# A change to a kernel

A Trainium2 kernel in Tile. Each change is traced through the code before it is run; then its result is given, and at the end why.

## The inputs

From the reference program:

~~~python
D_MODEL = 2048
BATCH = 1
SEQ = 512
DEPTH = 1
CHUNK = 64
EPS = 1e-6
HG_HEADS = 8
HG_KDIM = 128
HG_VDIM = 128
HG_KW = HG_HEADS * HG_KDIM
HG_VW = HG_HEADS * HG_VDIM
AT_HEADS = 8
AT_HDIM = 128
AT_W = AT_HEADS * AT_HDIM
BAND_CHUNKS = 9
REL_CLIP = 128
MIX_WIDTH = HG_VW + AT_W
IN_SPLITS = (HG_KW, HG_KW, HG_VW, HG_VW, AT_W, AT_W, AT_W)
IN_COLS = sum(IN_SPLITS)
D_FF = 5632
CONV_W = 3
kernel_name = "hybrid_hgrn2_chunkattn_convffn"
_drawn_inputs = setup_inputs
def setup_inputs(seed: int = 0) -> dict:
    key = jax.random.key(seed)
    ks = jax.random.split(key, 16)
    f32 = jnp.float32
    nrm = lambda k, shape, s: jax.random.normal(k, shape, f32) * s
    return {
        "x": nrm(ks[0], (BATCH, SEQ, D_MODEL), 1.0),
        "g_mix": 1.0 + nrm(ks[1], (DEPTH, D_MODEL), 0.02),
        "w_in": nrm(ks[2], (DEPTH, D_MODEL, IN_COLS), D_MODEL ** -0.5),
        "hg_lb": nrm(ks[3], (DEPTH + 1, HG_KW), 1.0),
        "hg_out_gain": 1.0 + nrm(ks[4], (DEPTH, HG_VW), 0.02),
        "q_gain": 1.0 + nrm(ks[5], (DEPTH, AT_HDIM), 0.02),
        "k_gain": 1.0 + nrm(ks[6], (DEPTH, AT_HDIM), 0.02),
        "rel_bias": nrm(ks[7], (DEPTH, AT_HEADS, 2 * REL_CLIP + 1), 0.1),
        "at_out_gain": 1.0 + nrm(ks[8], (DEPTH, AT_W), 0.02),
        "w_out": nrm(ks[9], (DEPTH, MIX_WIDTH, D_MODEL), MIX_WIDTH ** -0.5),
        "g_ffn": 1.0 + nrm(ks[10], (DEPTH, D_MODEL), 0.02),
        "w_up": nrm(ks[11], (DEPTH, D_MODEL, 2 * D_FF), D_MODEL ** -0.5),
        "conv_w": nrm(ks[12], (DEPTH, CONV_W, 2 * D_FF), CONV_W ** -0.5),
        "conv_b": nrm(ks[13], (DEPTH, 2 * D_FF), 0.02),
        "w_down": nrm(ks[14], (DEPTH, D_FF, D_MODEL), D_FF ** -0.5),
    }
def setup_inputs(seed=0):
    import zlib
    import numpy as np
    out = dict(_drawn_inputs(seed))
    spreads = {}
    factors = {'hg_out_gain': 84.957,
     'q_gain': 4.198,
     'k_gain': 4.667,
     'at_out_gain': 52.764,
     'g_ffn': 13.192,
     'conv_b': 12.95,
     'rel_bias': 3.009}
    for name, (base, spread) in spreads.items():
        noise = np.random.default_rng([zlib.crc32(name.encode()), seed]).standard_normal(out[name].shape)
        drawn = base * np.exp(spread * noise) if base else spread * noise
        out[name] = __import__('jax').numpy.asarray(drawn.astype(out[name].dtype))
    for name, factor in factors.items():
        out[name] = (out[name] * factor).astype(out[name].dtype)
    return out
~~~

## The kernel

This version passes the check below. Parts that the changes do not touch are left out, as marked.

~~~python
from contextlib import ExitStack
import concourse.bass as bass
import concourse.tile as tile
from concourse import mybir
from concourse.masks import make_identity
from concourse._compat import with_exitstack
F32 = mybir.dt.float32
F32R = mybir.dt.float32r
U8 = mybir.dt.uint8
AF = mybir.ActivationFunctionType
ALU = mybir.AluOpType
PSUM = bass.MemoryType.PSUM
P = 128
T = 512
KT = 16
NH = 8
NT = 4
EPS = 1e-6
NPAIR_FF = 44
N_WARM = 12
NGRP = 11
LEVELS = (64, 32, 16)
MASKED = ((16, 0, 16), (4, 0, 4), (8, 0, 4), (8, 4, 8), (2, 0, 2))
NM = 64 * len(MASKED)
EW = 639
NEG = -3.0e38
C_GMIX = 0
C_GFFN = C_GMIX + 16
C_LB0 = C_GFFN + 16
C_LB1 = C_LB0 + 8
C_HGAIN = C_LB1 + 8
C_ATGAIN = C_HGAIN + 8
C_QG = C_ATGAIN + 8
C_KG = C_QG + 1
C_CB = C_KG + 1
C_CW = C_CB + 88
NC = C_CW + 3 * 88
@with_exitstack
def block_kernel(ctx: ExitStack, tc: tile.TileContext, xT, wst, cols, bias_t, masks, yT):
    nc = tc.nc
    nc.scalar.preload_act_table_set("natural_log_exp_and_others")
    cst = ctx.enter_context(tc.tile_pool(name="cst", bufs=1))
    wp = ctx.enter_context(tc.tile_pool(name="wp", bufs=3))
    actp = ctx.enter_context(tc.tile_pool(name="actp", bufs=48))
    vop = ctx.enter_context(tc.tile_pool(name="vop", bufs=18))
    wkp = ctx.enter_context(tc.tile_pool(name="wkp", bufs=11))
    mvp = ctx.enter_context(tc.tile_pool(name="mvp", bufs=1))
    smp = ctx.enter_context(tc.tile_pool(name="smp", bufs=8))
    ps_mm = ctx.enter_context(tc.tile_pool(name="ps_mm", bufs=4, space=PSUM))
    ps_mx = ctx.enter_context(tc.tile_pool(name="ps_mx", bufs=4, space=PSUM))
    cnt = [0]
    def nm(s):
        cnt[0] += 1
        return f"{s}{cnt[0]}"
    def act_t():
        return actp.tile([P, T], F32R, tag="act", name=nm("act"))
    def vo_t():
        return vop.tile([P, T], F32, tag="vo", name=nm("vo"))
    def wk_t():
        return wkp.tile([P, T], F32, tag="wk", name=nm("wk"))
    def sm_t():
        return smp.tile([P, 8], F32, tag="sm", name=nm("sm"))
    def mm_t():
        return ps_mm.tile([P, T], F32, tag="mm", name=nm("mm"))
    def mx_t():
        return ps_mx.tile([P, T], F32, tag="mx", name=nm("mx"))
    V = nc.vector
    A = nc.scalar
    G = nc.gpsimd
    PE = nc.tensor
    def c3(ap, n):
        return ap.rearrange("p (a b) -> p a b", a=n)
    n_w = wst.shape[0]
    wstate = {"prep": 0, "use": 0}
    wq = []
    LOOK = 2
    def prep_w(n=1):
        i = wstate["prep"]
        if i >= n_w:
            return
        wstate["prep"] += 1
        raw = wp.tile([P, 1024], F32, tag="raw", name=nm("raw"))
        w = 1024 // n
        for j in range(n):
            nc.sync.dma_start(out=raw[:, j * w:(j + 1) * w], in_=wst[i][:, j * w:(j + 1) * w])
        hi = wp.tile([P, 1024], F32R, tag="whi", name=nm("whi"))
        lo = wp.tile([P, 1024], F32R, tag="wlo", name=nm("wlo"))
        for j in range(n):
            c = slice(j * w, (j + 1) * w)
            A.copy(out=hi[:, c], in_=raw[:, c])
        for j in range(n):
            c = slice(j * w, (j + 1) * w)
            V.tensor_tensor(out=lo[:, c], in0=raw[:, c], in1=hi[:, c].bitcast(F32), op=ALU.subtract)
        wq.append((hi, lo))
    def next_w():
        while len(wq) < 1 + LOOK and wstate["prep"] < n_w:
            prep_w()
        return wq.pop(0)
    def mm3(ps, sh, sl, mh, ml, start, stop):
        PE.matmul(ps, lhsT=sh, rhs=mh, start=start, stop=False)
        PE.matmul(ps, lhsT=sh, rhs=ml, start=False, stop=False)
        PE.matmul(ps, lhsT=sl, rhs=mh, start=False, stop=stop)
    colt = cst.tile([P, NC], F32, name="colt")
    gmx = cst.tile([P, KT], F32, name="gmx")
    xr = [vo_t() for _ in range(KT)]
    xh, xl = [], []
    def split_scaled(src, gcol, between=None):
        h = act_t()
        l = act_t()
        A.activation(h, src, AF.Copy, scale=gcol)
        if between:
            between()
        V.scalar_tensor_tensor(out=l, in0=src, scalar=gcol, in1=h.bitcast(F32), op0=ALU.mult, op1=ALU.subtract)
        return h, l
    def x_part(kt, between=None):
        h, l = split_scaled(xr[kt], gmx[:, kt:kt + 1], between)
        xh.append(h)
        xl.append(l)
    warm = cst.tile([P, P], F32, name="warm")
    V.memset(warm, 0.0)
    psw = mm_t()
    for i in range(N_WARM):
        PE.matmul(psw[:, 0:P], lhsT=warm, rhs=warm, start=True, stop=True)
    nc.sync.dma_start(out=gmx, in_=cols[:, C_GMIX:C_GMIX + KT])
    nc.sync.dma_start(out=xr[0], in_=xT[0])
    x_part(0, lambda: prep_w(2))
    nc.sync.dma_start(out=xr[1], in_=xT[1])
    x_part(1)
    for j in range(1, 3):
        nc.sync.dma_start(out=xr[2 * j], in_=xT[2 * j])
        prep_w()
        nc.sync.dma_start(out=xr[2 * j + 1], in_=xT[2 * j + 1])
    def col(i):
        return colt[:, i:i + 1]
    mask_t = cst.tile([P, NM], U8, name="mask_t")
    mask_eo = cst.tile([P, P], F32, name="mask_eo")
    kcol = cst.tile([P, 1], F32, name="kcol")
    def load_constants():
        nc.sync.dma_start(out=colt, in_=cols)
        mask_f = wk_t()
        nc.sync.dma_start(out=mask_f[:, :NM], in_=masks[:, :NM])
        V.tensor_copy(out=mask_t, in_=mask_f[:, :NM])
        nc.sync.dma_start(out=mask_eo, in_=masks[:, NM:])
        V.scalar_tensor_tensor(out=kcol, in0=col(C_QG), scalar=float(P) ** -0.5, in1=col(C_KG), op0=ALU.mult, op1=ALU.mult)
    ident = cst.tile([P, P], F32, name="ident")
    make_identity(nc, ident)
    one = cst.tile([P, 1], F32, name="one")
    V.memset(one, 1.0)
    epst = cst.tile([P, 1], F32, name="epst")
    V.memset(epst, EPS)
    on2048 = cst.tile([P, P], F32, name="on2048")
    G.memset(on2048, 1.0 / 2048)
    on1024 = cst.tile([P, P], F32, name="on1024")
    G.memset(on1024, 1.0 / 1024)
    on128 = cst.tile([P, P], F32, name="on128")
    G.memset(on128, 1.0 / 128)
    on1r = cst.tile([P, P], F32R, name="on1r")
    V.tensor_copy(out=on1r, in_=one.broadcast_to([P, P]))
    on128r = cst.tile([P, P], F32R, name="on128r")
    V.tensor_copy(out=on128r, in_=on128)
    rmask = cst.tile([P, T], F32, name="rmask")
    G.memset(rmask, 1.0)
    G.memset(c3(rmask, NT)[:, :, 0:1], 0.0)
    def rstd(r, ms):
        A.activation(r, ms, AF.Ln, bias=epst)
        A.activation(r, r, AF.Exp, scale=-0.5)
        t = wk_t()[:, :r.shape[1]]
        V.scalar_tensor_tensor(out=t, in0=ms, scalar=EPS, in1=r, op0=ALU.add, op1=ALU.mult)
        V.scalar_tensor_tensor(out=t, in0=t, scalar=-0.5, in1=r, op0=ALU.mult, op1=ALU.mult)
        V.scalar_tensor_tensor(out=r, in0=t, scalar=1.5, in1=r, op0=ALU.add, op1=ALU.mult)
    def wkr_t():
        return wkp.tile([P, T], F32R, tag="wk", name=nm("wkr"))
    def split_wk(src):
        h = wkr_t()
        l = wkr_t()
        A.copy(out=h, in_=src)
        V.tensor_tensor(out=l, in0=src, in1=h.bitcast(F32), op=ALU.subtract)
        return h, l
    def head_mean(ps, parts):
        PE.matmul(ps, lhsT=on128r, rhs=parts[0], start=True, stop=False)
        PE.matmul(ps, lhsT=on128r, rhs=parts[1], start=False, stop=True)
    lba = cst.tile([P, 8], F32, name="lba")
    lbb = cst.tile([P, 8], F32, name="lbb")
    lbd = cst.tile([P, 8], F32, name="lbd")
    def lower_bounds():
        l0 = colt[:, C_LB0:C_LB0 + 8]
        l1 = colt[:, C_LB1:C_LB1 + 8]
        m = sm_t()
        e0 = sm_t()
        e1 = sm_t()
        V.tensor_tensor(out=m, in0=l0, in1=l1, op=ALU.max)
        V.tensor_tensor(out=lba, in0=l0, in1=m, op=ALU.subtract)
        V.tensor_tensor(out=lbb, in0=l1, in1=m, op=ALU.subtract)
        A.activation(e0, lba, AF.Exp)
        A.activation(e1, lbb, AF.Exp)
        V.tensor_tensor(out=e0, in0=e0, in1=e1, op=ALU.add)
        A.activation(e0, e0, AF.Ln)
        V.tensor_tensor(out=lba, in0=lba, in1=e0, op=ALU.subtract)
        V.tensor_tensor(out=lbb, in0=lbb, in1=e0, op=ALU.subtract)
        V.tensor_tensor(out=lbd, in0=lbb, in1=lba, op=ALU.subtract)
    ssq = vo_t()
    R1 = cst.tile([P, T], F32, name="R1")
    r1c = cst.tile([P, NT], F32, name="r1c")
    def split(src):
        h = act_t()
        l = act_t()
        A.copy(out=h, in_=src)
        V.tensor_tensor(out=l, in0=src, in1=h.bitcast(F32), op=ALU.subtract)
        return h, l
    def sq_add(acc, src, first):
        if first:
            A.activation(acc, src, AF.Square)
        else:
            t = wk_t()
            A.activation(t, src, AF.Square)
            G.tensor_tensor(out=acc, in0=acc, in1=t, op=ALU.add)
    def finish_r1():
        ps = mm_t()
        PE.matmul(ps, lhsT=on2048, rhs=ssq, start=True, stop=True)
        ps2 = mm_t()
        for i in range(NT):
            PE.matmul(ps2[:, i:i + 1], lhsT=ssq[:, i * P:(i + 1) * P], rhs=on2048[:, 0:1], start=True, stop=True)
        rstd(r1c, ps2[:, 0:NT])
        rstd(R1, ps)
    gens = []
    def tick():
        for g in list(gens):
            try:
                next(g)
            except StopIteration:
                gens.remove(g)
    def drain():
        while gens:
            tick()
    def v_gemm(first=False):
        ps = [mx_t() if first else mm_t() for _ in range(NT)]
        for j in range(8):
            if first:
                if j >= 3:
                    nc.sync.dma_start(out=xr[2 * j], in_=xT[2 * j])
                    nc.sync.dma_start(out=xr[2 * j + 1], in_=xT[2 * j + 1])
                if j:
                    x_part(2 * j)
                    x_part(2 * j + 1)
            wh, wl = next_w()
            if j < 7:
                for k2 in range(2):
                    kt = 2 * j + k2
                    cs = slice(k2 * T, (k2 + 1) * T)
                    for i in range(NT):
                        ts_ = slice(i * P, (i + 1) * P)
                        mm3(ps[i], xh[kt][:, ts_], xl[kt][:, ts_], wh[:, cs], wl[:, cs], kt == 0, False)
                    if first:
                        sq_add(ssq, xr[kt], kt == 0)
                    tick()
            else:
                if first:
                    load_constants()
                    sq_add(ssq, xr[14], False)
                    sq_add(ssq, xr[15], False)
                for i in range(NT):
# ... lines 262 to 269 left out
    def v_evict(ps):
        out = []
        for i in range(NT):
            v = vo_t()
            if i % 2 == 0:
                V.tensor_scalar(out=v, in0=ps[i], scalar1=r1c[:, i:i + 1], scalar2=None, op0=ALU.mult)
            else:
                A.activation(v, ps[i], AF.Copy, scale=r1c[:, i:i + 1])
            out.append(v)
        return out
    def proj():
        ps = mm_t()
        for j in range(2):
            wh, wl = next_w()
            for k in range(8):
                kt = 8 * j + k
                cs = slice(k * P, (k + 1) * P)
                mm3(ps, wh[:, cs], wl[:, cs], xh[kt], xl[kt], kt == 0, kt == KT - 1)
                if k % 4 == 3:
                    tick()
        return ps
    def evict_r1(ps, alloc):
        x = alloc()
        V.tensor_tensor(out=x, in0=ps, in1=R1, op=ALU.mult)
        return x
    def log_sigmoid(x):
        t = wk_t()
        A.activation(t, x, AF.Abs)
        A.activation(t, t, AF.Exp, scale=-1.0)
        A.activation(t, t, AF.Ln, bias=one)
        V.scalar_tensor_tensor(out=t, in0=x, scalar=0.0, in1=t, op0=ALU.min, op1=ALU.subtract)
        return t
    def silu_in_place(x):
        s = log_sigmoid(x)
        A.activation(s, s, AF.Exp)
        G.tensor_tensor(out=x, in0=x, in1=s, op=ALU.mult)
    mixh, mixl = [None] * 16, [None] * 16
    def hg_mixer(h, vt, psf, psq, psg):
        hs = slice((h % 4) * P, (h % 4 + 1) * P)
# ... lines 309 to 312 left out
        ls = log_sigmoid(xf)
        V.tensor_tensor(out=xf, in0=ls, in1=xf, op=ALU.subtract)
        A.activation(xf, xf, AF.Exp, bias=bcol)
        k = xf
        yield
        V.tensor_scalar(out=ls, in0=ls, scalar1=dcol, scalar2=None, op0=ALU.add)
        t = wk_t()
        A.activation(t, ls, AF.Abs)
        A.activation(t, t, AF.Exp, scale=-1.0)
        A.activation(t, t, AF.Ln, bias=one)
        V.tensor_scalar(out=ls, in0=ls, scalar1=0.0, scalar2=acol, op0=ALU.max, op1=ALU.add)
        V.tensor_tensor(out=ls, in0=ls, in1=t, op=ALU.add)
# ... lines 325 to 328 left out
        yield
        def two(ap):
            return ap.rearrange("p (n two) -> p n two", two=2)
        k1 = wk_t()
# ... lines 333 to 336 left out
        A.copy(out=two(k1)[:, :, 1], in_=two(k)[:, :, 1])
# ... lines 338 to 340 left out
        V.tensor_tensor(out=u3, in0=b5[:, :, :, 2:4], in1=b5[:, :, :, 1:2].broadcast_to([P, NT, 32, 2]), op=ALU.subtract)
        A.activation(m3[:, :, 0:64], m3[:, :, 0:64], AF.Exp)
        V.tensor_tensor(out=u3, in0=u3, in1=q5[:, :, :, 2:4], op=ALU.mult)
        V.tensor_copy(out=m3[:, :, 64:P], in_=c3(q, NT)[:, :, 1:P:2])
# ... lines 345 to 347 left out
        A.copy(out=evp[:, 0:256], in_=ev)
        V.tensor_tensor(out=evp[:, 256:], in0=ev, in1=evp[:, 0:256].bitcast(F32), op=ALU.subtract)
# ... lines 350 to 353 left out
        V.tensor_tensor(out=kd3[:, 0:3], in0=b3[:, 0:3], in1=b3[:, 0:3, P - 1:P].broadcast_to([P, 3, P]), op=ALU.subtract)
# ... lines 355 to 359 left out
        def level_prep(hl):
            nb = T // (2 * hl)
            d = wk_t()
            d3, bb = d.rearrange("p (n h) -> p n h", n=nb), b.rearrange("p (n h) -> p n h", n=nb)
            V.tensor_tensor(out=d3, in0=bb, in1=bb[:, :, hl - 1:hl].broadcast_to([P, nb, 2 * hl]), op=ALU.subtract)
            d4, k4, q4 = [a.rearrange("p (n two h) -> p n two h", two=2, h=hl) for a in (d, k, q)]
            A.activation(d4[:, :, 0, :], d4[:, :, 0, :], AF.Exp, scale=-1.0)
            A.activation(d4[:, :, 1, :], d4[:, :, 1, :], AF.Exp)
            G.tensor_tensor(out=d4[:, :, 0, :], in0=d4[:, :, 0, :], in1=k4[:, :, 0, :], op=ALU.mult)
            V.tensor_tensor(out=d4[:, :, 1, :], in0=d4[:, :, 1, :], in1=q4[:, :, 1, :], op=ALU.mult)
            return d
# ... lines 371 to 373 left out
        at = wk_t()
        at3 = c3(at, NT)
        def place(mi, ps, p0, n):
            hl = MASKED[mi][0]
            mk = mask_t[:, mi * 64:(mi + 1) * 64].rearrange("p (n h) -> p n h", h=hl)
            for p in range(n):
                V.copy_predicated(at3[:, p0 + p].rearrange("p (n two h) -> p n two h", two=2, h=hl)[:, :, 1, :],
                                  mk, ps[:, p].rearrange("p (n h) -> p n h", h=hl))
# ... lines 382 to 384 left out
        V.tensor_tensor(out=at3[:, :, 0:P:2], in0=c3(pse[:, 0:256], NT),
                        in1=mask_eo[:, 0:64].unsqueeze(1).broadcast_to([P, NT, 64]), op=ALU.mult)
# ... lines 387 to 389 left out
        V.tensor_tensor(out=at3[:, :, 1:P:2], in0=psd[:, :, 64:P],
                        in1=mask_eo[:, 64:P].unsqueeze(1).broadcast_to([P, NT, 64]), op=ALU.mult)
# ... lines 392 to 396 left out
        V.tensor_copy(out=kn[:, 0:3 * P], in_=pskt[:, 0:3 * P])
        yield
        psl = None
        S = wk_t()
        for li, hl in enumerate(LEVELS):
            if li + 1 < len(LEVELS):
                dn = level_prep(LEVELS[li + 1])
            else:
# ... lines 405 to 410 left out
                m48 = mvp.tile([P, NT, 192], F32, tag="mv", name=nm("mv"))
# ... lines 412 to 456 left out
        for half in range(2):
# ... lines 458 to 475 left out
        psm = mx_t()
# ... lines 477 to 479 left out
        V.scalar_tensor_tensor(out=r, in0=pso, scalar=col(C_HGAIN + h), in1=r, op0=ALU.mult, op1=ALU.mult)
# ... lines 481 to 483 left out
    ssa = cst.tile([P, T], F32, name="ssa")
    def at_bias(h):
        bt = wk_t()
        nc.gpsimd.dma_start(out=bt, in_=bias_t[h])
        G.memset(bt[0:64, 448:512], NEG)
        return bt
    def at_mixer(h, vt, psq, psk, bt):
        hs = slice((h % 4) * P, (h % 4 + 1) * P)
        qh = evict_r1(psq, wk_t)
        kh = evict_r1(psk, wk_t)
        parts = []
# ... lines 495 to 517 left out
        def vor_t():
            return vop.tile([P, T], F32R, tag="vo", name=nm("vor"))
# ... lines 520 to 524 left out
        def scores(i):
# ... lines 526 to 530 left out
            else:
                mm3(pss[:, :n], qhi[:, c], qlo[:, c], khi[:, :n], klo[:, :n], True, True)
            s = wk_t()
            sm = sm_t()
            V.tensor_tensor(out=s[:, :n], in0=pss[:, :n], in1=bt[:, T - n:], op=ALU.add)
            V.tensor_reduce(out=sm[:, 0:1], in_=s[:, :n], axis=mybir.AxisListType.X, op=ALU.max, negate=True)
            A.activation(s[:, :n], s[:, :n], AF.Exp, bias=sm[:, 0:1], accum_out=sm[:, 1:2])
            V.reciprocal(out=sm[:, 2:3], in_=sm[:, 1:2])
            V.tensor_scalar(out=s[:, :n], in0=s[:, :n], scalar1=sm[:, 2:3], scalar2=None, op0=ALU.mult)
            return s
        def transposes(i, s):
            psp = mx_t()
            for j in range(i + 1):
                PE.transpose(out=psp[:, j * P:(j + 1) * P], in_=s[:, j * P:(j + 1) * P], identity=ident)
            for j in range(i + 1):
                src = psp[:, j * P:(j + 1) * P]
                if j == 3:
                    V.tensor_copy(out=pt3[:, 0:P], in_=src)
                else:
                    c = slice((i - j) * P, (i - j + 1) * P)
                    A.copy(out=pth[j][:, c], in_=src)
                    V.tensor_tensor(out=ptl[j][:, c], in0=src, in1=pth[j][:, c].bitcast(F32), op=ALU.subtract)
        ss = []
        for i in range(NT + 2):
            if i < NT:
                ss.append(scores(i))
            if i >= 2:
                transposes(i - 2, ss[i - 2])
            yield
        pso = mx_t()
        for j in range(3):
            c, n = slice(j * P, (j + 1) * P), T - j * P
            mm3(pso[:, j * P:], vhi[:, c], vlo[:, c], pth[j][:, :n], ptl[j][:, :n], j == 0, False)
        PE.matmul(pso[:, 3 * P:], lhsT=vt[3][:, hs], rhs=pt3[:, 0:P], start=False, stop=True)
        o = vo_t()
        A.activation(o, pso, AF.Copy, scale=col(C_ATGAIN + h))
        sq_add(ssa, pso, h == 0)
        oat[h] = o
    for blk in range(2):
        psv = v_gemm(first=(blk == 0))
        if blk:
            vt = v_evict(psv)
        for h in range(4 * blk, 4 * blk + 4):
# ... lines 574 to 578 left out
            pq = proj()
            pg = proj()
            g = hg_mixer(h, vt, pf, pq, pg)
            next(g)
            gens.append(g)
    for blk in range(2):
        vt = v_evict(v_gemm())
        for h in range(4 * blk, 4 * blk + 4):
# ... lines 587 to 590 left out
            next(g)
            gens.append(g)
    acc = [None] * KT
    def load_acc(c):
        if c < KT:
            acc[c] = vo_t()
            nc.gpsimd.dma_start(out=acc[c], in_=xT[c])
    def out_half(half, after):
        for c in range(KT):
            if half == 0:
                load_acc(c)
            wh, wl = next_w()
            ps = mm_t()
            for k in range(8):
                cs = slice(k * P, (k + 1) * P)
                m = half * 8 + k
                mm3(ps, wh[:, cs], wl[:, cs], mixh[m], mixl[m], k == 0, k == 7)
                if k == 3:
                    tick()
            tick()
            after(c, ps)
    def after_hg(c, ps):
        V.tensor_tensor(out=acc[c], in0=ps, in1=acc[c], op=ALU.add)
        if not gens:
            idle[0] += 1
            if idle[0] > 1:
                at_finish()
    idle = [0]
    def at_finish():
        if mixh[8] is None:
            psm = mx_t()
            PE.matmul(psm, lhsT=on1024, rhs=ssa, start=True, stop=True)
            r = wk_t()
            rstd(r, psm)
            for h in range(NH):
                V.tensor_tensor(out=oat[h], in0=oat[h], in1=r, op=ALU.mult)
                mixh[8 + h], mixl[8 + h] = split(oat[h])
    out_half(0, after_hg)
    drain()
    at_finish()
    hh, hl_ = [None] * KT, [None] * KT
    ss2 = ssa
    def after_at(c, ps):
        V.tensor_tensor(out=acc[c], in0=ps, in1=acc[c], op=ALU.add)
        hh[c], hl_[c] = split_scaled(acc[c], col(C_GFFN + c))
        sq_add(ss2, acc[c], c == 0)
    out_half(1, after_at)
    R2 = R1
    def finish_r2():
        psm = mx_t()
        PE.matmul(psm, lhsT=on2048, rhs=ss2, start=True, stop=True)
        rstd(R2, psm)
    def conv(ps, ct):
        u = wk_t()
        y = wk_t()
        V.tensor_tensor(out=u, in0=ps, in1=R2, op=ALU.mult)
        w = C_CW + 3 * ct
        A.activation(y, u, AF.Identity, bias=col(C_CB + ct), scale=col(w + 2))
        V.scalar_tensor_tensor(out=y[:, 1:], in0=u[:, :T - 1], scalar=col(w + 1), in1=y[:, 1:], op0=ALU.mult, op1=ALU.add)
        V.scalar_tensor_tensor(out=y[:, 2:], in0=u[:, :T - 2], scalar=col(w), in1=y[:, 2:], op0=ALU.mult, op1=ALU.add)
        return y
    def up_tile(first):
        ps = mm_t()
        for j in range(2):
            wh, wl = next_w()
            for k in range(8):
                kt = 8 * j + k
                cs = slice(k * P, (k + 1) * P)
                mm3(ps, wh[:, cs], wl[:, cs], hh[kt], hl_[kt], kt == 0, kt == KT - 1)
        if first:
            finish_r2()
        return ps
    def up_group(g):
        out = []
        for j in range(4 * g, 4 * g + 4):
            pa = up_tile(j == 0)
            ya = conv(pa, j)
            pg = up_tile(False)
            yg = conv(pg, NPAIR_FF + j)
            A.activation(yg, yg, AF.Silu)
            V.tensor_tensor(out=ya, in0=ya, in1=yg, op=ALU.mult)
            out.append(split(ya))
        return out
    def down_group(g, m):
        for c2 in range(8):
            wh, wl = next_w()
            for cc in range(2):
                c = 2 * c2 + cc
                parts = [slice(0, T)] if g < NGRP - 1 or c < KT - 1 else [slice(0, 256), slice(256, T)]
                pss = []
                for t in parts:
                    ps = mx_t()
                    pss.append(ps)
                    for k in range(4):
                        cs = slice((cc * 4 + k) * P, (cc * 4 + k + 1) * P)
                        mm3(ps[:, t], wh[:, cs], wl[:, cs], m[k][0][:, t], m[k][1][:, t], k == 0, k == 3)
                if g < NGRP - 1:
                    V.tensor_tensor(out=acc[c], in0=ps, in1=acc[c], op=ALU.add)
                    continue
                eng = nc.gpsimd if c < KT - 3 else nc.sync
                for t, ps in zip(parts, pss):
                    V.tensor_tensor(out=acc[c][:, t], in0=ps[:, t], in1=acc[c][:, t], op=ALU.add)
                    eng.dma_start(out=yT[c][:, t], in_=acc[c][:, t])
    prev = up_group(0)
    for g in range(1, NGRP):
        cur = up_group(g)
        down_group(g - 1, prev)
        prev = cur
    down_group(NGRP - 1, prev)
def _level_masks(np):
    m = np.zeros((P, len(MASKED) + 2, 64), np.float32)
    for li, (h, s0, s1) in enumerate(MASKED):
        up = [t for t in range(P) if (t // h) % 2 == 1]
        for i, t in enumerate(up):
            b = t // (2 * h)
            m[b * 2 * h + s0:b * 2 * h + s1, li, i] = 1
    for i in range(64):
        m[2 * i, -2, i] = 1
        m[2 * i:2 * i + 2, -1, i] = 1
    return m.reshape(P, NM + P)
def _tiles_ct(np, w):
    K, C = w.shape
    return w.reshape(2, 8, P, C // P, P).transpose(3, 0, 2, 1, 4).reshape(C // P, 2, P, 1024)
def _weight_stream(np, w_in, w_out, w_up, w_down):
    ct = _tiles_ct(np, w_in)
    hq, hf, hi, hg, aq, ak, av = [8 * i for i in range(7)]
    st = np.empty((408, P, 1024), np.float32)
    n = 0
    def put(a):
        nonlocal n
        a = a.reshape(-1, P, 1024)
        st[n:n + a.shape[0]] = a
        n += a.shape[0]
    def vblk(c0):
        w = w_in[:, c0:c0 + 512].reshape(8, 2, P, 512).transpose(0, 2, 1, 3)
        put(w)
    for blk in range(2):
        vblk(2048 + 512 * blk)
        for h in range(4 * blk, 4 * blk + 4):
            for s in (hf, hq, hg):
                put(ct[s + h])
    for blk in range(2):
        vblk(6144 + 512 * blk)
        for h in range(4 * blk, 4 * blk + 4):
            for s in (aq, ak):
                put(ct[s + h])
    for half in range(2):
        w = w_out[1024 * half:1024 * (half + 1)]
        put(w.reshape(8, P, 16, P).transpose(2, 1, 0, 3))
    cu = _tiles_ct(np, w_up)
    def up(g):
        for j in range(4 * g, 4 * g + 4):
            put(cu[j])
            put(cu[NPAIR_FF + j])
    def down(g):
        w = w_down[512 * g:512 * (g + 1)]
        put(w.reshape(4, P, 8, 2, P).transpose(2, 1, 3, 0, 4))
    up(0)
    for g in range(1, NGRP):
        up(g)
        down(g - 1)
    down(NGRP - 1)
    assert n == 408
    return st
def _colsT(np, a, n):
    return a.reshape(n, P).T
def kernel(x, g_mix, w_in, hg_lb, hg_out_gain, q_gain, k_gain, rel_bias, at_out_gain, w_out, g_ffn,
           w_up, conv_w, conv_b, w_down):
    import numpy as np
    import concourse.bacc as bacc
    from concourse.bass_utils import run_bass_kernel_spmd
    f = lambda a: np.asarray(a)
    x, g_mix, w_in, hg_lb, hg_out_gain, q_gain, k_gain, rel_bias, at_out_gain, w_out, g_ffn, w_up, conv_w, conv_b, w_down = map(
        f, (x, g_mix, w_in, hg_lb, hg_out_gain, q_gain, k_gain, rel_bias, at_out_gain, w_out, g_ffn, w_up, conv_w, conv_b, w_down))
    cols = np.empty((P, NC), np.float32)
    cols[:, C_GMIX:C_GMIX + 16] = _colsT(np, g_mix[0], 16)
    cols[:, C_GFFN:C_GFFN + 16] = _colsT(np, g_ffn[0], 16)
    cols[:, C_LB0:C_LB0 + 8] = _colsT(np, hg_lb[0], 8)
    cols[:, C_LB1:C_LB1 + 8] = _colsT(np, hg_lb[1], 8)
    cols[:, C_HGAIN:C_HGAIN + 8] = _colsT(np, hg_out_gain[0], 8)
    cols[:, C_ATGAIN:C_ATGAIN + 8] = _colsT(np, at_out_gain[0], 8)
    cols[:, C_QG] = q_gain[0]
    cols[:, C_KG] = k_gain[0]
    cols[:, C_CB:C_CB + 88] = _colsT(np, conv_b[0], 88)
    cols[:, C_CW:C_CW + 264] = conv_w[0].reshape(3, 88, P).transpose(2, 1, 0).reshape(P, 264)
    bias_e = np.empty((NH, EW), np.float32)
    bias_e[:, :384] = rel_bias[0][:, 256:257]
    bias_e[:, 384:] = rel_bias[0][:, 255:0:-1]
    bias_t = np.empty((NH, P, T), np.float32)
    for t in range(P):
        bias_t[:, t] = bias_e[:, P - 1 - t:P - 1 - t + T]
    arrays = {
        "xT": np.ascontiguousarray(x[0].T).reshape(KT, P, T),
        "wst": _weight_stream(np, w_in[0], w_out[0], w_up[0], w_down[0]),
        "cols": cols,
        "bias_t": bias_t,
        "masks": _level_masks(np),
    }
    nc = bacc.Bacc("TRN2", target_bir_lowering=False, num_devices=1)
    aps = {n: nc.dram_tensor(n, a.shape, mybir.dt.from_np(a.dtype), kind="ExternalInput").ap() for n, a in arrays.items()}
    yT = nc.dram_tensor("yT", (KT, P, T), F32, kind="ExternalOutput").ap()
    with tile.TileContext(nc) as tc:
        block_kernel(tc, aps["xT"], aps["wst"], aps["cols"], aps["bias_t"], aps["masks"], yT)
    r = run_bass_kernel_spmd(nc, [arrays], core_ids=[0])
    y = np.asarray(r.results[0]["yT"]).reshape(2048, T)
    return y.T.reshape(1, T, 2048)
~~~

## The check

Each version is built for the chip and then run in the instruction-level simulator with its race detector on. The run must end, and the outputs must be finite and agree with the reference within bounds. A version can fail by a data race, a semaphore race, a deadlock, NaN or inf, wrong values, a read of memory that it has not written, or a refusal by the build. The simulator fills memory that was never written with NaN and refuses most reads of bytes that still belong to an earlier tile. Tile gives a tile its slot at its first write; tiles of one tag take their slots in the order in which the code first writes them, while other ready work may be reordered; a deadlock over slots is found when the kernel is built.

## Change 1, to the kernel above

~~~diff
--- before.py
+++ after.py
@@ -6,6 +6,8 @@
 from concourse._compat import with_exitstack
 F32 = mybir.dt.float32
 F32R = mybir.dt.float32r
+F16 = mybir.dt.float16
+BF16 = mybir.dt.bfloat16
 U8 = mybir.dt.uint8
 AF = mybir.ActivationFunctionType
 ALU = mybir.AluOpType
@@ -19,7 +21,13 @@
 NPAIR_FF = 44
 N_WARM = 12
 NGRP = 11
+N_LEAD = 4
+H = 256
+BND = 16000.0
 LEVELS = (64, 32, 16)
+N_MIX = 144
+N_DOWN = N_MIX + 16 + 4 * (NPAIR_FF - N_LEAD)
+N_W = N_DOWN + 8 * NGRP
 MASKED = ((16, 0, 16), (4, 0, 4), (8, 0, 4), (8, 4, 8), (2, 0, 2))
 NM = 64 * len(MASKED)
 EW = 639
@@ -43,11 +51,13 @@
     wp = ctx.enter_context(tc.tile_pool(name="wp", bufs=3))
     actp = ctx.enter_context(tc.tile_pool(name="actp", bufs=48))
     vop = ctx.enter_context(tc.tile_pool(name="vop", bufs=18))
-    wkp = ctx.enter_context(tc.tile_pool(name="wkp", bufs=11))
-    mvp = ctx.enter_context(tc.tile_pool(name="mvp", bufs=1))
     smp = ctx.enter_context(tc.tile_pool(name="smp", bufs=8))
     ps_mm = ctx.enter_context(tc.tile_pool(name="ps_mm", bufs=4, space=PSUM))
     ps_mx = ctx.enter_context(tc.tile_pool(name="ps_mx", bufs=4, space=PSUM))
+    mixers = ctx.enter_context(ExitStack())
+    wkp = mixers.enter_context(tc.tile_pool(name="wkp", bufs=11))
+    mvp = mixers.enter_context(tc.tile_pool(name="mvp", bufs=1))
+    pools = {"wk": wkp}
     cnt = [0]
     def nm(s):
         cnt[0] += 1
@@ -57,7 +67,7 @@
     def vo_t():
         return vop.tile([P, T], F32, tag="vo", name=nm("vo"))
     def wk_t():
-        return wkp.tile([P, T], F32, tag="wk", name=nm("wk"))
+        return wkp.tile([P, T], F32, tag="wk", name=nm("wk")) if pools["wk"] else vo_t()
     def sm_t():
         return smp.tile([P, 8], F32, tag="sm", name=nm("sm"))
     def mm_t():
@@ -70,13 +80,12 @@
     PE = nc.tensor
     def c3(ap, n):
         return ap.rearrange("p (a b) -> p a b", a=n)
-    n_w = wst.shape[0]
-    wstate = {"prep": 0, "use": 0}
+    wstate = {"prep": 0, "end": N_MIX + 16}
     wq = []
     LOOK = 2
     def prep_w(n=1):
         i = wstate["prep"]
-        if i >= n_w:
+        if i >= wstate["end"]:
             return
         wstate["prep"] += 1
         raw = wp.tile([P, 1024], F32, tag="raw", name=nm("raw"))
@@ -93,7 +102,7 @@
             V.tensor_tensor(out=lo[:, c], in0=raw[:, c], in1=hi[:, c].bitcast(F32), op=ALU.subtract)
         wq.append((hi, lo))
     def next_w():
-        while len(wq) < 1 + LOOK and wstate["prep"] < n_w:
+        while len(wq) < 1 + LOOK and wstate["prep"] < wstate["end"]:
             prep_w()
         return wq.pop(0)
     def mm3(ps, sh, sl, mh, ml, start, stop):
@@ -156,6 +165,8 @@
     G.memset(on128, 1.0 / 128)
     on1r = cst.tile([P, P], F32R, name="on1r")
     V.tensor_copy(out=on1r, in_=one.broadcast_to([P, P]))
+    on1b = cst.tile([P, P], BF16, name="on1b")
+    V.tensor_copy(out=on1b, in_=one.broadcast_to([P, P]))
     on128r = cst.tile([P, P], F32R, name="on128r")
     V.tensor_copy(out=on128r, in_=on128)
     rmask = cst.tile([P, T], F32, name="rmask")
@@ -628,6 +639,12 @@
     out_half(0, after_hg)
     drain()
     at_finish()
+    mixers.close()
+    zp = ctx.enter_context(tc.tile_pool(name="zp", bufs=1))
+    urp = ctx.enter_context(tc.tile_pool(name="urp", bufs=4))
+    dgp = ctx.enter_context(tc.tile_pool(name="dgp", bufs=1))
+    cwp = ctx.enter_context(tc.tile_pool(name="cwp", bufs=3))
+    pools["wk"] = None
     hh, hl_ = [None] * KT, [None] * KT
     ss2 = ssa
     def after_at(c, ps):
@@ -640,63 +657,282 @@
         psm = mx_t()
         PE.matmul(psm, lhsT=on2048, rhs=ss2, start=True, stop=True)
         rstd(R2, psm)
-    def conv(ps, ct):
-        u = wk_t()
-        y = wk_t()
-        V.tensor_tensor(out=u, in0=ps, in1=R2, op=ALU.mult)
-        w = C_CW + 3 * ct
-        A.activation(y, u, AF.Identity, bias=col(C_CB + ct), scale=col(w + 2))
-        V.scalar_tensor_tensor(out=y[:, 1:], in0=u[:, :T - 1], scalar=col(w + 1), in1=y[:, 1:], op0=ALU.mult, op1=ALU.add)
-        V.scalar_tensor_tensor(out=y[:, 2:], in0=u[:, :T - 2], scalar=col(w), in1=y[:, 2:], op0=ALU.mult, op1=ALU.add)
+    def over_partitions(r, n):
+        t = sm_t()
+        V.tensor_reduce(out=t[:, 4:5], in_=r, axis=mybir.AxisListType.X, op=ALU.max)
+        dg = dgp.tile([P, P], BF16, tag="dg", name=nm("dg"))
+        A.activation(dg, ident, AF.Copy, scale=t[:, 4:5])
+        psm = mx_t()
+        PE.matmul(psm[:, 0:P], lhsT=on1b, rhs=dg, start=True, stop=True)
+        V.tensor_reduce(out=t[:, 0:1], in_=psm[:, 0:P], axis=mybir.AxisListType.X, op=ALU.max)
+        return t
+    def scale_of(m, bound):
+        V.tensor_scalar(out=m[:, 1:2], in0=m[:, 0:1], scalar1=1.01 / bound, scalar2=1e-30, op0=ALU.mult, op1=ALU.add)
+        V.reciprocal(out=m[:, 2:3], in_=m[:, 1:2])
+        return m
+    def junk_t():
+        return actp.tile([P, 1024], F16, tag="act", name=nm("junk"))
+    gs = cst.tile([P, KT], F32, name="gs")
+    inv_h = cst.tile([P, 1], F32, name="inv_h")
+    def scale_h():
+        g = colt[:, C_GFFN:C_GFFN + KT]
+        r = sm_t()
+        V.tensor_reduce(out=r[:, 0:1], in_=g, axis=mybir.AxisListType.X, op=ALU.max, apply_absolute_value=True)
+        m = scale_of(over_partitions(r[:, 0:1], 1), BND / 45.26)
+        V.tensor_copy(out=inv_h, in_=m[:, 1:2])
+        V.tensor_scalar(out=gs, in0=g, scalar1=m[:, 2:3], scalar2=None, op0=ALU.mult)
+    B11, B21, B22, T1, T2, T3, T4 = range(7)
+    thi, tlo = [None] * 8, [None] * 8
+    def t_prep(i):
+        z = zp.tile([P, 8, H], F32, tag="z", name=nm("z"))
+        c2 = lambda ap: ap.rearrange("p (a b) -> p a b", a=2)
+        V.scalar_tensor_tensor(out=z[:, 0:8:7, :], in0=c2(acc[i][:, :]), scalar=gs[:, i:i + 1], in1=c2(R2[:, :]), op0=ALU.mult, op1=ALU.mult)
+        V.scalar_tensor_tensor(out=z[:, 1:3, :], in0=c2(acc[i + 8][:, :]), scalar=gs[:, i + 8:i + 9], in1=c2(R2[:, :]), op0=ALU.mult, op1=ALU.mult)
+        b11, b21, b22, t1, t2, t3, t4, b12 = [z[:, j, :] for j in range(8)]
+        V.tensor_tensor(out=t1, in0=b11, in1=b12, op=ALU.subtract)
+        V.scalar_tensor_tensor(out=t2, in0=t1, scalar=-1.0, in1=b22, op0=ALU.mult, op1=ALU.subtract)
+        V.tensor_tensor(out=t3, in0=b22, in1=b12, op=ALU.subtract)
+        V.scalar_tensor_tensor(out=t4, in0=t2, scalar=-1.0, in1=b21, op0=ALU.mult, op1=ALU.subtract)
+        hs, ls = [], []
+        for o, n in ((0, 4), (4, 3)):
+            h = actp.tile([P, n, H], F16, tag="act", name=nm("th"))
+            l = actp.tile([P, n, H], F16, tag="act", name=nm("tl"))
+            A.copy(out=h, in_=z[:, o:o + n, :])
+            V.tensor_tensor(out=l, in0=z[:, o:o + n, :], in1=h, op=ALU.subtract)
+            hs += [h[:, j, :] for j in range(n)]
+            ls += [l[:, j, :] for j in range(n)]
+        thi[i], tlo[i] = hs, ls
+    def taps(u, ct, cw):
+        y = vo_t()
+        A.activation(y, u, AF.Identity, bias=col(C_CB + ct), scale=cw[:, 2:3])
+        V.scalar_tensor_tensor(out=y[:, 1:], in0=u[:, :T - 1], scalar=cw[:, 1:2], in1=y[:, 1:], op0=ALU.mult, op1=ALU.add)
+        V.scalar_tensor_tensor(out=y[:, 2:], in0=u[:, :T - 2], scalar=cw[:, 0:1], in1=y[:, 2:], op0=ALU.mult, op1=ALU.add)
         return y
-    def up_tile(first):
-        ps = mm_t()
-        for j in range(2):
+    ms, rms = [None] * NPAIR_FF, [None] * NGRP
+    def gated(j, ya, yg, out=None):
+        m = actp.tile([P, T], F32, tag="act", name=nm("m")) if out is None else out
+        A.activation(yg, yg, AF.Silu)
+        V.tensor_tensor(out=m, in0=ya, in1=yg, op=ALU.mult)
+        if j % 4 == 0:
+            rms[j // 4] = mrp.tile([P, 4], F32, tag="rm", name=nm("rm"))
+        A.activation(junk_t()[:, :T], m, AF.Abs, accum_out=rms[j // 4][:, j % 4:j % 4 + 1])
+        ms[j] = m
+    groups = {}
+    def m_scale(g):
+        m = mrp.tile([P, 4], F32, tag="mg", name=nm("mg"))
+        t = scale_of(over_partitions(rms[g], 4), BND)
+        V.tensor_copy(out=m[:, 1:3], in_=t[:, 1:3])
+        groups[g] = (m, [None] * 4)
+    def m_split(j):
+        m, parts = groups[j // 4]
+        t = actp.tile([P, 1024], F16, tag="act", name=nm("mhl"))
+        A.activation(t[:, :T], ms[j], AF.Copy, scale=m[:, 2:3])
+        V.scalar_tensor_tensor(out=t[:, T:], in0=ms[j], scalar=m[:, 2:3], in1=t[:, :T], op0=ALU.mult, op1=ALU.subtract)
+        parts[j % 4] = t
+        ms[j] = None
+    todo, ready, later = [], [], []
+    def take(n_ahead):
+        while len(ready) < 1 + n_ahead and todo:
+            todo.pop(0)()
+        return ready.pop(0)
+    def ur_t():
+        return urp.tile([P, 1024], F32, tag="ur", name=nm("ur"))
+    def raw_t():
+        return wp.tile([P, 1024], F32, tag="raw", name=nm("raw"))
+    def load(t, i):
+        nc.sync.dma_start(out=t, in_=wst[i])
+        return t
+    def load_sum(t, i, k):
+        nc.sync.dma_start(out=t, in_=wst[i])
+        nc.gpsimd.dma_start(out=t, in_=wst[k], accum_op=ALU.add)
+        return t
+    n_split = [0]
+    def split16(x, s):
+        n_split[0] += 1
+        t = wp.tile([P, 2048], F16, tag=("whi", "wlo")[n_split[0] % 2], name=nm("whl"))
+        A.activation(t[:, 0:1024], x, AF.Copy, scale=s)
+        V.scalar_tensor_tensor(out=t[:, 1024:], in0=x, scalar=s, in1=t[:, 0:1024], op0=ALU.mult, op1=ALU.subtract)
+        return t
+    def abs_sums(r, tiles):
+        for k, t in enumerate(tiles):
+            A.activation(junk_t(), t, AF.Abs, accum_out=r[:, k:k + 1])
+    units = {}
+    def unit_loads(j):
+        u = units.setdefault(j, {})
+        i = N_MIX + 16 + 4 * (j - N_LEAD)
+        u.update(a22=load(ur_t(), i + 3), s1=load_sum(ur_t(), i + 2, i + 3), a11=load(ur_t(), i), a12=load(ur_t(), i + 1))
+    def unit_scale(j):
+        u = units[j]
+        r = sm_t()
+        abs_sums(r, [u[n] for n in ("a11", "a12", "a22", "s1")])
+        m = scale_of(over_partitions(r[:, 0:4], 4), BND)
+        V.tensor_tensor(out=m[:, 3:4], in0=m[:, 1:2], in1=inv_h, op=ALU.mult)
+        cw = cwp.tile([P, 2, 3], F32, tag="cw", name=nm("cw"))
+        w = C_CW + 3 * j
+        A.activation(cw, c3(colt[:, C_CW:C_CW + 3 * 88], 2)[:, :, 3 * j:3 * j + 3], AF.Copy, scale=m[:, 3:4])
+        u["s"], u["cw"] = m[:, 2:3], cw
+    def plan_unit(j):
+        u = units.setdefault(j, {})
+        def whl(n):
+            ready.append(split16(u[n], u["s"]))
+        def start():
+            if "s" not in u:
+                unit_scale(j)
+            whl("a22")
+        def s2():
+            V.tensor_tensor(out=u["a11"], in0=u["s1"], in1=u["a11"], op=ALU.add)
+            whl("a11")
+        def s4():
+            V.tensor_tensor(out=u["a12"], in0=u["a11"], in1=u["a12"], op=ALU.add)
+            whl("a12")
+            if j + 1 < NPAIR_FF:
+                unit_loads(j + 1)
+        def s3():
+            i = N_MIX + 16 + 4 * (j - N_LEAD)
+            u["s3"] = load_sum(raw_t(), i, i + 2)
+            whl("s3")
+        todo.extend([start, lambda: whl("a11"), lambda: whl("s1"), s2, lambda: whl("a12"), s4, s3])
+    def plan_downs(ds):
+        st = {}
+        def scale():
+            st["raw"] = [load(raw_t(), N_DOWN + 8 * g + c2) for g, c2 in ds]
+            r = sm_t()
+            abs_sums(r, st["raw"])
+            st["m"] = scale_of(over_partitions(r[:, 0:len(ds)], len(ds)), BND)
+        def one(k):
+            if k == 0:
+                scale()
+            ready.append((split16(st["raw"][k], st["m"][:, 2:3]), st["m"]))
+        todo.extend([lambda k=k: one(k) for k in range(len(ds))])
+    def product(ps, b):
+        t = take(3)
+        for k in range(8):
+            cs = slice(k * P, (k + 1) * P)
+            cl = slice(1024 + k * P, 1024 + (k + 1) * P)
+            mm3(ps, t[:, cs], t[:, cl], thi[k][b], tlo[k][b], k == 0, k == 7)
+        if later:
+            later.pop(0)()
+    def up_unit(j):
+        bank = [mm_t() for _ in range(4)]
+        z = zp.tile([P, 8, H], F32, tag="z", name=nm("z"))
+        s1, u2, v = z[:, 7, :], z[:, 4, :], z[:, 5:7, :]
+        two = lambda ap: ap.unsqueeze(1).broadcast_to([P, 2, H])
+        b = lambda i: c3(bank[i], 2)
+        product(bank[3][:, H:], T4)
+        product(bank[0][:, 0:H], B11)
+        A.copy(out=s1, in_=bank[0][:, 0:H])
+        product(bank[2][:, 0:H], T1)
+        product(bank[1][:, H:], T2)
+        product(bank[1][:, 0:H], B21)
+        V.tensor_tensor(out=z[:, 0:5:4, :], in0=b(1), in1=two(s1), op=ALU.add)
+        product(bank[3][:, 0:H], B22)
+        product(bank[2][:, H:], T3)
+        V.tensor_tensor(out=v, in0=b(2), in1=two(u2), op=ALU.add)
+        V.tensor_tensor(out=z[:, 1:3, :], in0=b(3), in1=v, op=ALU.add)
+        V.tensor_tensor(out=z[:, 3, :], in0=bank[2][:, H:], in1=v[:, 0, :], op=ALU.add)
+        cw = units.pop(j)["cw"]
+        zf = z.rearrange("p a b -> p (a b)")
+        ya = taps(zf[:, 0:T], j, cw[:, 0])
+        yg = taps(zf[:, T:2 * T], NPAIR_FF + j, cw[:, 1])
+        gated(j, ya, yg)
+    def lead_taps(j, u, out=None):
+        ys = [taps(u[e], ct, colt[:, C_CW + 3 * ct:C_CW + 3 * ct + 3]) for e, ct in enumerate((j, NPAIR_FF + j))]
+        gated(j, *ys, out=out)
+    def evict_r2(ps, out):
+        V.tensor_tensor(out=out, in0=ps, in1=R2, op=ALU.mult)
+        return out
+    def lead():
+        half = N_LEAD // 2
+        spare = [ssa, rmask]
+        n = 0
+        for j in range(half):
+            u = c3(ur_t(), 2)
+            for e in range(2):
+                ps = mm_t()
+                for h in range(2):
+                    wh, wl = next_w()
+                    for k in range(8):
+                        cs = slice(k * P, (k + 1) * P)
+                        kt = 8 * h + k
+                        mm3(ps, wh[:, cs], wl[:, cs], hh[kt], hl_[kt], kt == 0, kt == KT - 1)
+                        if n == 0 and k == 3:
+                            finish_r2()
+                    if n % 2 == 1:
+                        t_prep(n // 2)
+                    n += 1
+                evict_r2(ps, u[:, e])
+            lead_taps(j, [u[:, 0], u[:, 1]], spare[j])
+        pss = [mm_t() for _ in range(2 * half)]
+        for i in range(8):
             wh, wl = next_w()
-            for k in range(8):
-                kt = 8 * j + k
-                cs = slice(k * P, (k + 1) * P)
-                mm3(ps, wh[:, cs], wl[:, cs], hh[kt], hl_[kt], kt == 0, kt == KT - 1)
-        if first:
-            finish_r2()
-        return ps
-    def up_group(g):
-        out = []
-        for j in range(4 * g, 4 * g + 4):
-            pa = up_tile(j == 0)
-            ya = conv(pa, j)
-            pg = up_tile(False)
-            yg = conv(pg, NPAIR_FF + j)
-            A.activation(yg, yg, AF.Silu)
-            V.tensor_tensor(out=ya, in0=ya, in1=yg, op=ALU.mult)
-            out.append(split(ya))
-        return out
-    def down_group(g, m):
-        for c2 in range(8):
-            wh, wl = next_w()
-            for cc in range(2):
-                c = 2 * c2 + cc
-                parts = [slice(0, T)] if g < NGRP - 1 or c < KT - 1 else [slice(0, 256), slice(256, T)]
-                pss = []
-                for t in parts:
-                    ps = mx_t()
-                    pss.append(ps)
-                    for k in range(4):
-                        cs = slice((cc * 4 + k) * P, (cc * 4 + k + 1) * P)
-                        mm3(ps[:, t], wh[:, cs], wl[:, cs], m[k][0][:, t], m[k][1][:, t], k == 0, k == 3)
-                if g < NGRP - 1:
-                    V.tensor_tensor(out=acc[c], in0=ps, in1=acc[c], op=ALU.add)
-                    continue
-                eng = nc.gpsimd if c < KT - 3 else nc.sync
-                for t, ps in zip(parts, pss):
-                    V.tensor_tensor(out=acc[c][:, t], in0=ps[:, t], in1=acc[c][:, t], op=ALU.add)
-                    eng.dma_start(out=yT[c][:, t], in_=acc[c][:, t])
-    prev = up_group(0)
-    for g in range(1, NGRP):
-        cur = up_group(g)
-        down_group(g - 1, prev)
-        prev = cur
-    down_group(NGRP - 1, prev)
+            for e, kt in enumerate((i, i + 8)):
+                for c in range(2 * half):
+                    cs = slice((4 * e + c) * P, (4 * e + c + 1) * P)
+                    mm3(pss[c], wh[:, cs], wl[:, cs], hh[kt], hl_[kt], i + e == 0, i + e == 8)
+            if i % 2 == 1:
+                t_prep(4 + i // 2)
+            if i == 4:
+                unit_scale(N_LEAD)
+        us = [evict_r2(ps, actp.tile([P, T], F32, tag="act", name=nm("u"))) for ps in pss]
+        later.extend([lambda j=j: lead_taps(half + j, us[2 * j:2 * j + 2]) for j in range(half)])
+    def down(g, c2):
+        t, sw = take(3)
+        mg, parts = groups[g]
+        inv = sw[:, 3:4]
+        V.tensor_tensor(out=inv, in0=sw[:, 1:2], in1=mg[:, 1:2], op=ALU.mult)
+        for cc in range(2):
+            c = 2 * c2 + cc
+            last = g == NGRP - 1
+            ps = mx_t()
+            cuts = [slice(0, T)] if not last or c < KT - 1 else [slice(0, H), slice(H, T)]
+            pss = [ps] if len(cuts) == 1 else [ps, mx_t()]
+            for ps, ts_ in zip(pss, cuts):
+                for k in range(4):
+                    cs = slice((cc * 4 + k) * P, (cc * 4 + k + 1) * P)
+                    cl = slice(1024 + (cc * 4 + k) * P, 1024 + (cc * 4 + k + 1) * P)
+                    m = parts[k]
+                    mm3(ps[:, ts_], t[:, cs], t[:, cl], m[:, ts_], m[:, T + ts_.start:T + ts_.stop], k == 0, k == 3)
+            eng = nc.gpsimd if c < KT - 3 else nc.sync
+            for ps, ts_ in zip(pss, cuts):
+                V.scalar_tensor_tensor(out=acc[c][:, ts_], in0=ps[:, ts_], scalar=inv, in1=acc[c][:, ts_], op0=ALU.mult, op1=ALU.add)
+                if last:
+                    eng.dma_start(out=yT[c][:, ts_], in_=acc[c][:, ts_])
+    mrp = ctx.enter_context(tc.tile_pool(name="mrp", bufs=2))
+    steps = []
+    queue = [(g, c2) for g in range(NGRP) for c2 in range(8)]
+    done = 0
+    for j in range(N_LEAD, NPAIR_FF):
+        steps.append(j)
+        plan_unit(j)
+        n = 0 if j == 4 else 3 if j < 7 else 2
+        ds = queue[done:done + n]
+        done += n
+        for k in range(0, len(ds), 2):
+            plan_downs(ds[k:k + 2])
+        steps += ds
+    for k in range(done, len(queue), 2):
+        plan_downs(queue[k:k + 2])
+    steps += queue[done:]
+    scale_h()
+    unit_loads(N_LEAD)
+    lead()
+    A.activation(colt[:, C_CW + 3 * (NPAIR_FF + N_LEAD):C_CW + 3 * 88], colt[:, C_CW + 3 * (NPAIR_FF + N_LEAD):C_CW + 3 * 88], AF.Copy, scale=-1.0)
+    for st in steps:
+        if isinstance(st, tuple):
+            down(*st)
+            continue
+        up_unit(st)
+        if st == N_LEAD:
+            m_scale(0)
+            for j in range(4):
+                m_split(j)
+        elif st % 4 == 3:
+            g = st // 4
+            later.append(lambda g=g: (m_scale(g), m_split(4 * g)))
+            later.extend([lambda j=j: m_split(j) for j in range(4 * g + 1, 4 * g + 4)])
+        if st == NPAIR_FF - 1:
+            while later:
+                later.pop(0)()
 def _level_masks(np):
     m = np.zeros((P, len(MASKED) + 2, 64), np.float32)
     for li, (h, s0, s1) in enumerate(MASKED):
@@ -714,7 +950,7 @@
 def _weight_stream(np, w_in, w_out, w_up, w_down):
     ct = _tiles_ct(np, w_in)
     hq, hf, hi, hg, aq, ak, av = [8 * i for i in range(7)]
-    st = np.empty((408, P, 1024), np.float32)
+    st = np.zeros((N_W, P, 1024), np.float32)
     n = 0
     def put(a):
         nonlocal n
@@ -738,19 +974,26 @@
         w = w_out[1024 * half:1024 * (half + 1)]
         put(w.reshape(8, P, 16, P).transpose(2, 1, 0, 3))
     cu = _tiles_ct(np, w_up)
-    def up(g):
-        for j in range(4 * g, 4 * g + 4):
-            put(cu[j])
-            put(cu[NPAIR_FF + j])
-    def down(g):
+    def down(g, c2, m):
         w = w_down[512 * g:512 * (g + 1)]
-        put(w.reshape(4, P, 8, 2, P).transpose(2, 1, 3, 0, 4))
-    up(0)
-    for g in range(1, NGRP):
-        up(g)
-        down(g - 1)
-    down(NGRP - 1)
-    assert n == 408
+        put(w.reshape(4, P, 8, 2, P).transpose(2, 1, 3, 0, 4)[c2:c2 + m])
+    assert n == N_MIX
+    for j in range(N_LEAD // 2):
+        put(cu[j])
+        put(cu[NPAIR_FF + j])
+    lead = [c for j in range(N_LEAD // 2, N_LEAD) for c in (j, NPAIR_FF + j)]
+    for i in range(8):
+        for e, kt in enumerate((i, i + 8)):
+            w = w_up.reshape(KT, P, 2 * NPAIR_FF, P)[kt][:, lead]
+            st[n, :, 512 * e:512 * (e + 1)] = w.reshape(P, -1)
+        n += 1
+    assert n == N_MIX + 16
+    for j in range(N_LEAD, NPAIR_FF):
+        put(cu[j])
+        put(cu[NPAIR_FF + j])
+    for g in range(NGRP):
+        down(g, 0, 8)
+    assert n == N_W
     return st
 def _colsT(np, a, n):
     return a.reshape(n, P).T
~~~

### Trace

1. The diff in order.
- Constants, and `N_MIX`=144, so `N_DOWN`=144+16+160=320 and `N_W`=320+88=408.
- `wkp`/`mvp` move to an inner stack that is closed after `at_finish()`. `wk_t` then falls back to tag `vo`.
- `prep_w`/`next_w` stop at 160.
- `on1b` is added.
- New pools: `zp` 1×8 KiB, `urp` 4×4 KiB, `dgp`, `cwp`, `mrp`.
- The FFN is rewritten: fp16 splits, a seven-product Winograd form in `up_unit`, a four-unit `lead`, and a queue of `down` steps.
- The gate part of `colt` is negated after `lead()`.
- The host weight stream is reordered.

2. Space, in bytes. Freed: 11×2048 + 3072 = 25600. Taken: 8192 + 16384 + 256 + 96 + 128 = 25056, small slots padded to 32, plus, in `cst`, `on1b` 256, `gs` 64 and `inv_h` 32, giving 25408. The later pools need less than was freed, but the `cst` tiles also lie beside `wkp` and `mvp` and raise that phase by 352, so space likely closes.

3. Host stream: 144 + 8 (two lead units, 4 tiles each) + 8 (interleaved) = 160, then 40×4 = 160 gives 320, then 88 gives 408. The assertion `n == N_W` holds, and unit j starts at `N_MIX + 16 + 4*(j-4)` in the order a11, a12, a21, a22, as `unit_loads` indexes it.

4. Are all eight `thi` entries filled? In `lead` the line `n += 1` sits inside `for h`, so n runs 0..7 and `t_prep(0..3)` fire at n=1,3,5,7. The second loop, at i=1,3,5,7, gives 4..7. All are filled.

5. Does the algebra close? `t1=b11-b12`, `t2=-(b11-b12+b22)`, `t3=b22-b12`, `t4=b11-b12+b22-b21`. The weights are s1=a21+a22, s2=s1+a11, s4=s2+a12, s3=a11+a21. These are Winograd's sums with the second output row negated. The take order a22, a11, s1, s2, a12, s4, s3 matches T4, B11, T1, T2, B21, B22, T3. So `zf[:, 0:T]` is the value half and `zf[:, T:2T]` is minus the gate half. The gate taps must therefore be negated for every j from 4 on.

6. PSUM halves: `bank[3][:, H:]` is finished before `bank[3][:, 0:H]` opens with start=True. The Trainium skill's PSUM page says such a start clears the written-bits of the bank, not its data, and no group is open then. Only the written half of `bank[0]` is read. Closed.

7. Is the negation in time for unit 4? `if i == 4: unit_scale(N_LEAD)` inside `lead` computes `cw` from `colt` columns `C_CW`+144..146 (132+12). The in-place `scale=-1.0` starts at 3*(44+4)=144 but is written after `lead()`. `start` skips a second scaling because `"s"` is already in `u`. Unit 4 would therefore use positive gate taps on a negated gate: 128 of 5632 channels wrong. Units 5 and up scale after the negation. This is a value fault if the kernel runs.

8. `act` slots, 48: `hh`/`hl_` 32 plus `t_prep(0..3)` 16 fill all 48. The junk tile of `lead_taps(1)` then needs a 49th. Does it lock? `hh[0]`, `hl_[0]`, `hh[8]`, `hl_[8]` free after i=0 of the second loop, whose matmuls do not read the junk or its sums. That slot wait alone is finite. At the end: 32 t tiles, 4 `us`, a few `m` and parts, within 48.

9. `vo` slots, 18: `acc` holds 16. `rstd` needs one more, and `taps` needs two (`ya`, `yg`), both freed by the multiply in `gated`. Closed.

10. `ur` slots, 4. The call order at the bottom is `scale_h()`, `unit_loads(N_LEAD)`, `lead()`. `unit_loads(4)` writes a22, s1, a11, a12 by DMA: four tiles, all four slots. `lead` then runs `u = c3(ur_t(), 2)` for j=0, first written by `evict_r2(ps, u[:, e])`: a fifth tile of tag `ur`. Which of the four is released before it?
- The last reads of all four are in `plan_unit`: `whl("a22")`, `whl("a11")`, `whl("s1")`, and the s2/s4 steps. They run only from `take` in `up_unit(4)`, after `lead()`.
- `unit_scale` inside `lead` also reads them, but is not the last reader.

11. Could the scheduler pull the a22 split forward to free its slot? `split16` takes a tile of tag `wlo` (n_split=1), 3 bufs. Those slots are filled in code order, behind the `lo` tiles of stream tiles 144..159. The a22 tile needs the slot of the third from last, 157, released by the matmuls at i=5 of the second loop.

12. Those matmuls write `pss = [mm_t() for _ in range(4)]`. Tag `mm` has 4 slots, held by the four `ps` of the first loop: j=0 e=0, j=0 e=1, j=1 e=0, j=1 e=1. `pss[0]` needs the j=0 e=0 tile released, whose reader is `evict_r2` into `u`. That write waits for an `ur` slot. The cycle is: `u` write → release of a22 → split of a22 into `wlo` → matmuls at i=5 → `pss` bank → evict into `u`. Reordering other ready work does not open it, since same-tag first writes keep code order and the four loads come first.

13. Are the other three `ur` tiles freer? a11 is split next, then s1, and a12 last; each split sits further back in `whi`/`wlo` and behind the same matmuls. No exit.

14. New operands: accumulating DMAs go from `nc.gpsimd`, where the Trainium skill's DMA page places accumulation. GpSimd touches no PSUM in the new code, and fp16 matmuls write fp32 PSUM. Nothing here fails before the slots do.

15. Weighing. Step 7 gives wrong values, but only in a kernel that gets built. Steps 10 to 13 give a cycle over `ur`, `wlo` and `mm` slots that exists on every schedule and is met while the kernel is built. The forecast is a deadlock.

Verdict before the run: it deadlocks (chance of passing: 3 in 100).

### Result

The version deadlocked.

~~~text
DeadlockException: Deadlock detected!
Tile ur1393_7792 (needed by I-7877, InstTensorTensor from kernel.py::842) is waiting for a slot of tag 'ur' of pool 'urp' (bufs=4); all of that tag's slots are held by ur1389_7783, ur1390_7785, ur1391_7788, ur1392_7790.
Tile z1444_8107 (needed by I-8108, InstTensorScalarPtr from kernel.py::689) is waiting for a slot of tag 'z' of pool 'zp' (bufs=1); all of that tag's slots are held by z1432_8030.
Tile mm1452_8135 (needed by I-8145, InstMatmult from kernel.py::109) is waiting for a slot of tag 'mm' of pool 'ps_mm' (bufs=4); all of that tag's slots are held by mm1394_7793, mm1408_7878, mm1425_7969, mm1437_8046.
Tile whi1460_8171 (needed by I-8173, InstTensorCopy from kernel.py::99) is waiting for a slot of tag 'whi' of pool 'wp' (bufs=3); all of that tag's slots are held by whi1439_8049, whi1442_8079, whi1457_8141.
Tile raw1478_8289 (needed by I-8290, InstDMACopy from kernel.py::94) is waiting for a slot of tag 'raw' of pool 'wp' (bufs=3); all of that tag's slots are held by raw1459_8169, raw1467_8214, raw1470_8244.
If the tiles on a line above must be live at the same time, raise bufs= for their tag or give some of them another tag.
  line 1035, in kernel: with tile.TileContext(nc) as tc:
~~~

## Trying a fix

Steps 10 to 13 found it: ur1393_7792 is the first `u` of `lead`, and ur1389_7783 to ur1392_7790 are the four tiles of `unit_loads(N_LEAD)`. Those loads must follow both `u` tiles. Step 7's late negation, hidden until now, is mended too.

~~~diff
--- before.py
+++ after.py
@@ -863,4 +863,5 @@
                 evict_r2(ps, u[:, e])
             lead_taps(j, [u[:, 0], u[:, 1]], spare[j])
+        unit_loads(N_LEAD)
         pss = [mm_t() for _ in range(2 * half)]
         for i in range(8):
@@ -915,7 +916,6 @@
     steps += queue[done:]
     scale_h()
-    unit_loads(N_LEAD)
+    A.activation(colt[:, C_CW + 3 * (NPAIR_FF + N_LEAD):C_CW + 3 * 88], colt[:, C_CW + 3 * (NPAIR_FF + N_LEAD):C_CW + 3 * 88], AF.Copy, scale=-1.0)
     lead()
-    A.activation(colt[:, C_CW + 3 * (NPAIR_FF + N_LEAD):C_CW + 3 * 88], colt[:, C_CW + 3 * (NPAIR_FF + N_LEAD):C_CW + 3 * 88], AF.Copy, scale=-1.0)
     for st in steps:
         if isinstance(st, tuple):
~~~

Both `u` tiles now come first; a22 and s1 take the two spare `ur` slots, a11 and a12 those that `taps` frees, before `unit_scale(N_LEAD)` at i=4. No tile is added. The lead gates end at tap column 143, so negating from 144 before `lead()` leaves them alone and reaches unit 4. The main risk is a later slot cycle, in `act` or `sm`, or a race that the deadlock hid; the counts look sufficient. Chance of passing: 80 in 100.

The patched version passed the check.

The run confirms that the build ends and the values agree, though the patched version was not run on a chip. The patch cures the slot cycle for the check and keeps the whole rewrite. It gives up placing unit 4's loads ahead of the first loop of `lead`. The run tested both hunks together, so it does not prove that the late negation alone would have failed. No other printed place needs the same mend.

## Why change 1 failed

The deciding rule is given with the check: tiles of one tag are first written in code order, so with all four slots held, the fifth `ur` tile waits until an earlier one has had its last read. Before the change there was no tag `ur`; weights came through `raw`, `whi` and `wlo` in the order of their use.

The second rule is program order on `colt`: `unit_scale(N_LEAD)` copies the taps as they stand then, so a later negation cannot reach them.

On a chip. The build stops while the instructions are being ordered, so no program exists and nothing reaches a chip.

The trace in hindsight. The forecast was right. Step 10 decided it, with steps 11 to 13 closing the ring.

Recounted: the a22 split would take the `wlo` slot of stream tile 157, used at i=5 (152+5), as step 11 has it; the messages show the stop already at i=0, on `pss[0]`. The trace did not foresee the `z` line, a side branch: the junk of `lead_taps(0)`, which waits for `u`, is written in code before the `act` tiles of `t_prep(2)`, so that step cannot release its `z`.

The second fault, step 7, is real by the code, but no run showed it alone: the failing version never got past the build.

To carry over. When a prefetch stands ahead of a phase that draws tiles of the same tag, count the prefetched tiles and those that the phase holds at once against `bufs`. If together they exceed it, enough of the prefetched tiles must have last readers that do not wait for that phase.
